# A change to a kernel

A Trainium2 kernel in Tile for eight cores. Each change is traced through the code before it is run; then its result is given, and at the end why.

## The inputs

From the reference program:

~~~python
D_MODEL = 1024
BATCH = 1
SEQ = 1024
DEPTH = 1
SSM_GROUP = 16
SSM_WIDTH = D_MODEL // 2
SSM_GROUPS = SSM_WIDTH // SSM_GROUP
SSM_STATE = 64
CONV_WIDTH = D_MODEL
CONV_K = 3
D_FF = 4 * D_MODEL
NORM_EPS = 1e-6
DT_MIN = 1e-3
DT_MAX = 1e-1
SPLIT_SIZES = (SSM_WIDTH, CONV_WIDTH, CONV_WIDTH, CONV_WIDTH, D_MODEL, D_MODEL)
IN_COLS = sum(SPLIT_SIZES)
SPLIT_POINTS = tuple(int(v) for v in np.cumsum(SPLIT_SIZES)[:-1])
kernel_name = "hybrid_s5_shortconv_gated_block"
~~~

The reference program's inputs, by name, type and shape, before any split over the cores:

~~~text
x: bfloat16 [1, 1024, 1024]
norm_mix_g: bfloat16 [1, 1024]
w_in: bfloat16 [1, 1024, 5632]
b_in: bfloat16 [1, 5632]
lam_re: bfloat16 [1, 32, 64]
lam_im: bfloat16 [1, 32, 64]
log_dt: bfloat16 [1, 32]
ssm_b_re: bfloat16 [1, 32, 64, 16]
ssm_b_im: bfloat16 [1, 32, 64, 16]
ssm_c_re: bfloat16 [1, 32, 16, 64]
ssm_c_im: bfloat16 [1, 32, 16, 64]
ssm_d: bfloat16 [1, 512]
w_glu_a: bfloat16 [1, 512, 1024]
w_glu_b: bfloat16 [1, 512, 1024]
conv_w: bfloat16 [1, 3, 1024]
conv_b: bfloat16 [1, 1024]
w_conv_out: bfloat16 [1, 1024, 1024]
w_out: bfloat16 [1, 1024, 1024]
norm_mlp_g: bfloat16 [1, 1024]
w_ff1: bfloat16 [1, 1024, 4096]
w_ff2: bfloat16 [1, 4096, 1024]
norm_final_g: bfloat16 [1024]
~~~

## The kernel

This version passes the check below. Lines that stand in the diff are not repeated here, as marked.

~~~python
import contextlib
import concourse.bass as bass
import concourse.tile as tile
from concourse import mybir
from concourse.libnrt import (
    PhysicalAddress,
    get_dma_mask_from_physical,
    logical_to_physical_core_id,
)
from concourse.masks import make_identity
BF = mybir.dt.bfloat16
F32 = mybir.dt.float32
AF = mybir.ActivationFunctionType
OP = mybir.AluOpType
POOL = mybir.EngineType.Pool
EPS = 1e-6
# ... lines 17 to 24 stand in the diff
    return {
        "lam_re": (None, every, None),
        "lam_im": (None, every, None),
        "log_dt": (None, every),
        "ssm_b_re": (None, every, None, None),
        "ssm_b_im": (None, every, None, None),
        "ssm_c_re": (None, every, None, None),
        "ssm_c_im": (None, every, None, None),
        "ssm_d": (None, every),
        "conv_w": (None, None, every),
        "conv_b": (None, every),
        "w_ff1": (None, None, "hbm"),
        "w_ff2": (None, "hbm", None),
    }
def _peer(arm, rank):
    lg = arm.logical - arm.logical % 8 + rank
    phys = logical_to_physical_core_id(lg, arm.node_id_4, trn_type="TRN2")
    pa = PhysicalAddress.from_phys(phys)
    return pa, get_dma_mask_from_physical(arm.pa.phys, phys)
def kernel(tc: tile.TileContext, ins: dict, outs: list) -> None:
    nc = tc.nc
# ... lines 46 to 52 stand in the diff
        contextlib.ExitStack() as early_stack,
    ):
        early = early_stack.enter_context(tc.tile_pool(name="early", bufs=1))
        def T(name, shape, dt=BF):
            return (sb if name in KEEP else early).tile(shape, dt, name=name)
# ... lines 58 to 126 stand in the diff
        w_o = T("w_o", [128, 8, 1024])
        w_f1 = T("w_f1", [128, 8, 2048])
        for dst, name in ((w_gb, "w_glu_b"), (w_ga, "w_glu_a")):
            src = ins[name][0].rearrange("(r g a) d -> g r a d", r=8, g=4)
            for gi in range(4):
                sy.dma_start(out=dst[:, gi, :], in_=src[gi])
        for dst, name, n in ((w_co, "w_conv_out", 8), (w_o, "w_out", 8)):
            src = ins[name][0].rearrange("(k p) d -> p k d", p=128)
            for k in range(n):
                sy.dma_start(out=dst[:, k, :], in_=src[:, k, :])
        src = ins["w_ff1"][0].rearrange("(k p) f -> p k f", p=128)
        for q in range(2):
            for k in range(8):
                sy.dma_start(out=w_f1[:, k, 1024 * q : 1024 * q + 1024], in_=src[:, k, 1024 * q : 1024 * q + 1024])
        z_mine = T("z_mine", [128, 4, 128])
        z_all = T("z_all", [128, 4, 128])
        c_mine = T("c_mine", [128, 8, 128])
        c_all = T("c_all", [128, 8, 128])
        g_mine = T("g_mine", [128, 2, 8, 128])
        g_all = T("g_all", [128, 8, 2, 128])
        V0, V1, V2, V3, V4, V5, V6, V7, NK = 0, 9, 18, 26, 34, 42, 50, 51, 52
        kv = T("kv", [128, NK], F32)
        ph = T("ph", [128, NK], F32)
        cidx = T("cidx", [128, 128], F32)
        iota = lambda o, pat, base: g.iota(o, pattern=pat, base=base, channel_multiplier=0, allow_small_or_imprecise_dtypes=True)
        iota(kv[:, 0:18].rearrange("p (a b) -> p a b", a=2), [[0, 2], [1, 9]], 0)
        iota(kv[:, 18:34].rearrange("p (a b) -> p a b", a=2), [[0, 2], [1, 8]], 1)
        iota(kv[:, 34:50].rearrange("p (a b) -> p a b", a=2), [[0, 2], [-1, 8]], 7)
        v.memset(kv[:, 50:52], 1.0)
        iota(cidx[:], [[1, 128]], 0)
        phases = [(0.25, 0.5), (0.5, 0.75), (0.5, 0.25), (0.75, 0.5), (0.25, 0.0), (0.5, 0.25), (0.25, 0.25), (0.0, 0.0)]
        edges = [V0, V1, V2, V3, V4, V5, V6, V7, NK]
        for i, (a, b) in enumerate(phases):
            v.memset(ph[0:64, edges[i] : edges[i + 1]], a)
            v.memset(ph[64:128, edges[i] : edges[i + 1]], b)
        W2PI = 6.28317
        ph2 = T("ph2", [128, 2], F32)
        rb = T("rb", [128, 2], F32)
        v.memset(ph2[:, 0:1], 0.25)
        v.memset(ph2[0:64, 1:2], 0.0)
        v.memset(ph2[64:128, 1:2], 0.5)
        v.tensor_scalar(out=rb[:], in0=ph2[:], scalar1=W2PI, scalar2=None, op0=OP.mult)
        zwin = T("zwin", [128, 4, 240])
        g.memset(zwin[:], 0.0)
        vbuf = T("vbuf", [128, 10, 128])
# ... lines 172 to 202 stand in the diff
                    te.transpose(pt[:, j, :], x_nat[:, t0 + j, 128 * k : 128 * k + 128], ident[:])
                if k % 2 == 0:
                    s.activation(xT[:, k, t0 : t0 + 4, :], pt[:], AF.Copy, scale=g_mix(k))
                else:
                    v.tensor_scalar(out=xT[:, k, t0 : t0 + 4, :], in0=pt[:], scalar1=g_mix(k), scalar2=None, op0=OP.mult)
        fl = lambda t: t[:].rearrange("p a b c -> p (a b c)")
        fl3 = lambda t: t.rearrange("p a b -> p (a b)")
        dt_t = T("dt_t", [128, 4], F32)
        lrdt = T("lrdt", [128, 4], F32)
        theta = T("theta", [128, 4], F32)
        turns = T("turns", [128, 4], F32)
        f1 = T("f1", [128, 4], F32)
        f8 = T("f8", [128, 4], F32)
        f8r = T("f8r", [128, 4], F32)
        cyc = T("cyc", [128, 4, NK], F32)
        cyr = T("cyr", [128, 4, NK], F32)
        ex = T("ex", [128, 4, NK], F32)
        pwr = T("pwr", [128, 4, NK], F32)
        rho = T("rho", [128, 4], F32)
        base = T("base", [128, 4, 128], F32)
        rot = T("rot", [128, 2, 4, 128], F32)
        decay = T("decay", [128, 4, 128], F32)
        wn = T("wn", [128, 4, 8, 16])
        ca = T("ca", [128, 4, 9, 16])
        cas = T("cas", [128, 4, 8, 16])
        def ssm_angles():
            s.activation(dt_t[:], ldt[:], AF.Exp)
            v.tensor_tensor(out=theta[:], in0=lam_im, in1=dt_t[:], op=OP.mult)
            v.tensor_tensor(out=lrdt[:], in0=lam_re, in1=dt_t[:], op=OP.mult)
            v.tensor_scalar(out=turns[:], in0=theta[:], scalar1=1.0 / TWO_PI, scalar2=MAGIC, op0=OP.mult, op1=OP.add)
            v.tensor_scalar(out=turns[:], in0=turns[:], scalar1=-MAGIC, scalar2=None, op0=OP.add)
            C1, C2 = 6.28125, 0.0019350051879882812
            C3 = TWO_PI - C1 - C2
            red = theta
            for c in (C1, C2, C3):
                v.scalar_tensor_tensor(out=red[:], in0=turns[:], scalar=-c, in1=red[:], op0=OP.mult, op1=OP.add)
            v.tensor_scalar(out=f1[:], in0=red[:], scalar1=1.0 / TWO_PI, scalar2=-0.5, op0=OP.mult, op1=OP.max)
            v.tensor_scalar(out=f1[:], in0=f1[:], scalar1=0.5, scalar2=8.0, op0=OP.min, op1=OP.mult)
            v.tensor_scalar(out=f8r[:], in0=f1[:], scalar1=MAGIC, scalar2=None, op0=OP.add)
            v.tensor_scalar(out=f8r[:], in0=f8r[:], scalar1=-MAGIC, scalar2=None, op0=OP.add)
            v.tensor_sub(f8[:], f1[:], f8r[:])
            v.tensor_scalar(out=f1[:], in0=f1[:], scalar1=0.125, scalar2=None, op0=OP.mult)
            bc = lambda t: t[:].unsqueeze(2).to_broadcast([128, 4, NK])
            kb = lambda t: t[:].unsqueeze(1).to_broadcast([128, 4, NK])
            v.tensor_tensor(out=cyc[:], in0=bc(f1), in1=kb(kv), op=OP.mult)
            v.tensor_tensor(out=ex[:], in0=bc(lrdt), in1=kb(kv), op=OP.mult)
            v.tensor_tensor(out=cyc[:], in0=cyc[:], in1=kb(ph), op=OP.add)
            v.tensor_scalar(out=cyr[:], in0=cyc[:], scalar1=MAGIC, scalar2=None, op0=OP.add)
            v.scalar_tensor_tensor(out=cyc[:], in0=cyr[:], scalar=-MAGIC, in1=cyc[:], op0=OP.add, op1=OP.subtract)
            s.activation(ex[:], ex[:], AF.Exp)
            s.activation(rho[:], lrdt[:], AF.Exp, scale=8.0)
            fb = f8[:].unsqueeze(2).to_broadcast([128, 4, 128])
            cb = cidx[:].unsqueeze(1).to_broadcast([128, 4, 128])
            g.tensor_tensor(out=base[:], in0=fb, in1=cb, op=OP.mult)
            s.activation(cyc[:], cyc[:], AF.Sin, scale=-6.2831845)
            v.tensor_tensor(out=pwr[:], in0=cyc[:], in1=ex[:], op=OP.mult)
            for i in range(2):
                e = v if i == 0 else v
                e.tensor_scalar(out=rot[:, i], in0=base[:], scalar1=ph2[:, i : i + 1], scalar2=MAGIC, op0=OP.add, op1=OP.add)
                e.scalar_tensor_tensor(out=rot[:, i], in0=rot[:, i], scalar=-MAGIC, in1=base[:], op0=OP.add, op1=OP.subtract)
                s.activation(rot[:, i], rot[:, i], AF.Sin, scale=-W2PI, bias=rb[:, i : i + 1])
            g.tensor_copy(decay[:], rho[:].unsqueeze(2).to_broadcast([128, 4, 128]))
            g.memset(decay[:, :, 0:1], 0.0)
        def ssm_matrices():
            er = T("er", [128, 4, 2], F32)
            q = T("q", [128, 4, 2], F32)
            q2 = T("q2", [128, 4, 2], F32)
            den = T("den", [128, 4], F32)
            dn2 = T("dn2", [128, 4], F32)
            v.tensor_tensor(out=den[:], in0=lam_re, in1=lam_re, op=OP.mult)
            v.tensor_tensor(out=dn2[:], in0=lam_im, in1=lam_im, op=OP.mult)
            v.tensor_tensor(out=den[:], in0=den[:], in1=dn2[:], op=OP.add)
            v.reciprocal(den[:], den[:])
            v.tensor_scalar(out=pwr[:, :, V6 : V6 + 1], in0=pwr[:, :, V6 : V6 + 1], scalar1=-1.0, scalar2=None, op0=OP.add)
            v.tensor_tensor(out=er[:], in0=pwr[:, :, V6 : V6 + 2], in1=den[:].unsqueeze(2).to_broadcast([128, 4, 2]), op=OP.mult)
            v.tensor_tensor(out=q[:], in0=er[:], in1=lam_re.unsqueeze(2).to_broadcast([128, 4, 2]), op=OP.mult)
            v.tensor_tensor(out=q2[:], in0=er[:], in1=lam_im.unsqueeze(2).to_broadcast([128, 4, 2]), op=OP.mult)
            v.tensor_tensor(out=q[:, :, 0], in0=q[:, :, 0], in1=q2[:, :, 1], op=OP.add)
            v.tensor_tensor(out=q[:, :, 1], in0=q[:, :, 1], in1=q2[:, :, 0], op=OP.subtract)
            bb = T("bb", [128, 2, 4, 16], F32)
            bt = T("bt", [128, 2, 4, 16], F32)
            qb = lambda i: q[:, :, i].unsqueeze(1).unsqueeze(3).to_broadcast([128, 2, 4, 16])
            v.tensor_tensor(out=bb[:], in0=ynat[:], in1=qb(0), op=OP.mult)
            v.tensor_tensor(out=bt[:], in0=ynat[:], in1=qb(1), op=OP.mult)
            v.tensor_tensor(out=bb[:, 0], in0=bb[:, 0], in1=bt[:, 1], op=OP.subtract)
# ... lines 288 to 309 stand in the diff
                te.matmul(ps[:], w_in[:, k, col : col + 128], xT[:, k, 4 * half : 4 * half + 4, :], start=k == 0, stop=k == 7)
            return ps
# ... lines 312 to 338 stand in the diff
                for k in range(8):
                    te.matmul(psu[:, t, :], xT[:, k, t, :], w_in[:, k, 0:64], start=k == 0, stop=k == 7)
            u_nat = T("u_nat", [128, 4, 8, 16])
            v.tensor_tensor(
                out=u_nat[:],
                in0=psu[:].rearrange("p t (g a) -> p g t a", g=4),
                in1=b_u[:].rearrange("p (g a) -> p g a", g=4).unsqueeze(2).to_broadcast([128, 4, 8, 16]),
                op=OP.add,
            )
            ptu = PS("tp", [128, 4, 128], BF, 2)
            for gi in range(4):
                te.transpose(ptu[:, gi, :], u_nat[:, gi].rearrange("p t a -> p (t a)"), ident[:])
            uT = T("uT", [128, 4, 128])
            v.tensor_copy(uT[:], ptu[:])
            wT = T("wT", [128, 4, 128])
            wTs = T("wTs", [128, 4, 128])
            ptw = PS("tp", [128, 4, 128], BF, 2)
            for gi in range(4):
                te.transpose(ptw[:, gi, :], wn[:, gi].rearrange("p t a -> p (t a)"), ident[:])
            v.tensor_copy(wT[:], ptw[:])
            v.tensor_copy(wTs[:, :, 0:64], ptw[:, :, 64:128])
            v.tensor_copy(wTs[:, :, 64:128], ptw[:, :, 0:64])
            dl = T("dl", [128, 4, 128])
            psd = PS("mm", [128, 4, 128], F32, 6)
            for gi in range(4):
                for t in range(8):
                    te.matmul(
                        psd[:, gi, 16 * t : 128],
                        zwin[:, gi, 112 - 16 * t : 240 - 16 * t],
                        ca[:, gi, 0 : 8 - t, :].rearrange("p k a -> p (k a)"),
                        start=t == 0,
                        stop=t == 7,
                    )
            for gi in range(4):
                v.scalar_tensor_tensor(out=dl[:, gi, :], in0=ident[:], scalar=dcol[:, gi : gi + 1], in1=psd[:, gi, :], op0=OP.mult, op1=OP.add)
            psw = PS("mm", [128, 4, 128], F32, 6)
            psx = PS("mm", [128, 4, 128], F32, 6)
            for gi in range(4):
                te.matmul(psw[:, gi, :], wT[:, gi, :], uT[:, gi, :], start=True, stop=True)
            for gi in range(4):
                te.matmul(psx[:, gi, :], wTs[:, gi, :], uT[:, gi, :], start=True, stop=True)
            f3 = lambda t: t.rearrange("p a b -> p (a b)")
            v1 = T("v1", [128, 4, 128], F32)
            v2 = T("v2", [128, 4, 128], F32)
            st = T("st", [128, 4, 128], F32)
            v.tensor_tensor(out=f3(v1[:]), in0=f3(psw[:]), in1=f3(rot[:, 0]), op=OP.mult)
            v.tensor_tensor(out=f3(v2[:]), in0=f3(psx[:]), in1=f3(rot[:, 1]), op=OP.mult)
            v.tensor_tensor(out=f3(v1[:]), in0=f3(v1[:]), in1=f3(v2[:]), op=OP.add)
            v.tensor_tensor_scan(out=f3(st[:]), data0=f3(decay[:]), data1=f3(v1[:]), initial=0.0, op0=OP.mult, op1=OP.add)
            p1 = T("p1", [128, 4, 128])
            p2 = T("p2", [128, 4, 128])
            v.tensor_tensor(out=f3(p1[:]), in0=f3(st[:]), in1=f3(rot[:, 0]), op=OP.mult)
            v.tensor_tensor(out=f3(p2[:]), in0=f3(st[:]), in1=f3(rot[:, 1]), op=OP.mult)
            psy = PS("mm", [128, 4, 128], F32, 6)
            for gi in range(4):
                te.matmul(psy[:, gi, :], dl[:, gi, :], uT[:, gi, :], start=True, stop=False)
                te.matmul(psy[:, gi, 1:128], ca[:, gi, 1:9, :].rearrange("p k a -> p (k a)"), p1[:, gi, 0:127], start=False, stop=False)
                te.matmul(psy[:, gi, 1:128], cas[:, gi].rearrange("p k a -> p (k a)"), p2[:, gi, 0:127], start=False, stop=True)
            s.activation(f3(z_mine[:]), f3(psy[:]), AF.Gelu_apprx_tanh)
            inc = cc.remote_dma_broadcast_einops(z_all[:], z_mine[:], remote_sem=s_z, rearrange="R (S a) g c -> S (R a) g c")
            cc.wait_inc(s_z, inc, acquire=[z_all[:]])
            conv_in(0)
            conv_in(1)
# ... lines 402 to 410 stand in the diff
            gates(1)
            inc = cc.remote_dma_broadcast_einops(g_all[:], g_mine[:], remote_sem=s_g, rearrange="R p i S c -> S p R i c")
            cc.wait_inc(s_g, inc, acquire=[g_all[:]])
            xg = T("xg", [128, 8, 128])
            for b in range(2):
                pt = PS("tp", [128, 4, 128], BF, 2)
                for j in range(4):
                    k = 4 * b + j
                    te.transpose(pt[:, j, :], x_own[:, 0, 128 * k : 128 * k + 128], ident[:])
                for j in range(4):
                    k = 4 * b + j
                    v.tensor_scalar(out=xg[:, k, :], in0=pt[:, j, :], scalar1=g_mlp(k), scalar2=None, op0=OP.mult)
        early_stack.close()
        early = early_stack.enter_context(tc.tile_pool(name="late", bufs=1, reuse_waits="tile"))
        w_f2 = T("w_f2", [128, 16, 1024])
        src = ins["w_ff2"][0].rearrange("(k p) d -> p k d", p=128)
        for k in range(16):
# ... lines 428 to 444 stand in the diff
            for b in range(2):
                psa = PS("mm", [128, 4, 128], F32, 6)
                psb = PS("mm", [128, 4, 128], F32, 6)
                for ps, w in ((psb, w_gb), (psa, w_ga)):
                    for j in range(4):
                        c0 = 512 * b + 128 * j
                        for k in range(4):
                            te.matmul(ps[:, j, :], w[:, k, c0 : c0 + 128], z_all[:, k, :], start=k == 0, stop=k == 3)
                sg = T("sg%d" % b, [128, 4, 128])
                s.activation(f3(sg[:]), f3(psb[:]), AF.Sigmoid)
                a = slice(4 * b, 4 * b + 4)
                v.tensor_tensor(out=sg[:], in0=sg[:], in1=gall[:, a, :], op=OP.mult)
                v.tensor_tensor(out=ya[:, a, :], in0=sg[:], in1=psa[:], op=OP.mult)
            for b in range(2):
                psc = PS("mm", [128, 4, 128], F32, 6)
                for j in range(4):
                    c0 = 512 * b + 128 * j
                    for k in range(8):
                        te.matmul(psc[:, j, :], w_co[:, k, c0 : c0 + 128], c_all[:, k, :], start=k == 0, stop=k == 7)
                a = slice(4 * b, 4 * b + 4)
                yb = T("yb%d" % b, [128, 4, 128], F32)
# ... lines 466 to 477 stand in the diff
                s.activation(mo[:, 4 * b : 4 * b + 4, :], pso[:], AF.Copy)
            for arm in tc.SwitchCoreId([POOL], n=256):
# ... lines 480 to 545 stand in the diff
~~~

## The check

Each version is built for the chip and then run in the instruction-level simulator with its race detector on. The run must end, and the outputs must be finite and agree with the reference within bounds. A version can fail by a data race, a semaphore race, a deadlock, NaN or inf, wrong values, a read of memory that it has not written, or a refusal by the build. The simulator fills memory that was never written with NaN and refuses most reads of bytes that still belong to an earlier tile. Tile gives a tile its slot at its first write; tiles of one tag take their slots in the order in which the code first writes them, while other ready work may be reordered; a deadlock over slots is found when the kernel is built.

## Change 1, to the kernel above

~~~diff
--- before.py
+++ after.py
@@ -17,8 +17,8 @@
 MAGIC = 12582912.0
 TWO_PI = 6.283185307179586
 KEEP = {
-    "x_own", "cols", "g_fin", "w_ga", "w_gb", "w_co", "w_o", "w_f1", "z_mine", "z_all",
-    "c_mine", "c_all", "g_mine", "g_all", "xg", "ident", "pw_exp",
+    "x_own", "cols", "g_fin", "w_ga", "w_gb", "w_co", "w_o", "w_f1", "x_tl", "pairs", "z_mine", "z_all",
+    "c_mine", "c_all", "g_mine", "g_all", "xg", "ident", "sqrt_eps", "colt",
 }
 def input_shard_spec():
     every = ("core_a", "core_b", "hbm")
@@ -46,7 +46,7 @@
     out = outs[0]
     v, s, g, te, sy = nc.vector, nc.scalar, nc.gpsimd, nc.tensor, nc.sync
     pid = sy.partition_id()
-    pid_a = s.partition_id()
+    pid_g = g.partition_id()
     with (
         tc.tile_pool(name="sb", bufs=1) as sb,
         tc.tile_pool(name="ps", bufs=1, space=bass.MemoryType.PSUM) as pp,
@@ -58,69 +58,69 @@
         ident = T("ident", [128, 128])
         make_identity(nc, ident[:])
         pw_exp = T("pw_exp", [128, 4], F32)
+        warm = T("warm", [128, 512])
+        v.memset(warm[:], 0.0)
         v.memset(pw_exp[:], -0.5)
+        psw_ = pp.tile([128, 512], F32, name="mm", tag="mm", bufs=6)
+        for i in range(13):
+            te.matmul(psw_[:], warm[:, 0:128], warm[:], start=True, stop=True)
+        s.activation(warm[:, 0:1], warm[:, 0:1], AF.Exp)
+        pairs = T("pairs", [128, 128], F32)
+        for n in range(2):
+            v.tensor_tensor(out=pairs[:, 64 * n : 64 * n + 64], in0=ident[:, 0:64], in1=ident[:, 64:128], op=OP.add)
+        sqrt_eps = T("sqrt_eps", [128, 1], F32)
+        v.memset(sqrt_eps[:], EPS)
         x_nat = T("x_nat", [128, 8, 1024])
         w_in = T("w_in", [128, 8, 704])
-        NR = 37
-        rows = T("rows", [NR, 128])
+        rows = T("rows", [16, 128])
+        rowt = T("rowt", [21, 128])
         ldt = T("ldt", [128, 4])
         cnat = T("cnat", [64, 2, 2, 64])
         ynat = T("ynat", [128, 2, 4, 16])
         b_u = T("b_u", [128, 64])
         x_own = T("x_own", [128, 1, 1024])
-        g_fin = T("g_fin", [128, 1024])
+        g_fin = T("g_fin", [128, 512])
         xsrc = ins["x"][0].rearrange("(c t) d -> c t d", t=8)
         wsrc = ins["w_in"][0].rearrange("(k p) f -> p k f", p=128)
-        def load_x(t):
-            sy.dma_start(out=x_nat[:, t, :], in_=xsrc[:, t, :])
+        def load_x(t, n=1):
+            sy.dma_start(out=x_nat[:, t : t + n, :], in_=xsrc[:, t : t + n, :])
         load_x(0)
         for i, nm in enumerate(("lam_re", "lam_im")):
             s.dma_start(
-                out=rows[25 + 4 * i : 29 + 4 * i, :].rearrange("g (h n) -> g h n", h=2),
+                out=rows[8 + 4 * i : 12 + 4 * i, :].rearrange("g (h n) -> g h n", h=2),
                 in_=ins[nm][0].unsqueeze(1).to_broadcast([4, 2, 64]),
             )
         s.dma_start(out=ldt[:], in_=ins["log_dt"][0].partition_broadcast(128))
         load_x(1)
+        load_x(2, 2)
         s.dma_start(out=rows[0:8, :], in_=ins["norm_mix_g"][0].rearrange("(k p) -> k p", p=128))
-        load_x(2)
-        sy.dma_start(out=rows[8:16, :], in_=ins["norm_mlp_g"][0].rearrange("(k p) -> k p", p=128))
-        sy.dma_start(
-            out=rows[16:19, :],
-            in_=ins["b_in"][0, 512:3584].rearrange("(i r p) -> i r p", i=3, p=128)[:, bass.ds(pid, 1), :],
-        )
-        load_x(3)
-        sy.dma_start(
-            out=rows[19:21, :],
-            in_=ins["b_in"][0, 3584:5632].rearrange("(r i p) -> i r p", i=2, p=128)[:, bass.ds(pid, 1), :],
-        )
-        sy.dma_start(out=rows[21:24, :], in_=ins["conv_w"][0])
-        sy.dma_start(out=rows[24:25, :], in_=ins["conv_b"][:, :])
-        sy.dma_start(
-            out=rows[33:37, :].rearrange("g (t a) -> g t a", t=8),
-            in_=ins["ssm_d"][0].rearrange("(g a) -> g a", a=16).unsqueeze(1).to_broadcast([4, 8, 16]),
-        )
         sy.dma_start(out=w_in[:, :, 448:704], in_=wsrc[:, :, bass.ds(pid * 256 + 3584, 256)])
-        load_x(4)
-        for i, (cn, bn) in enumerate((("ssm_c_re", "ssm_b_re"), ("ssm_c_im", "ssm_b_im"))):
+        load_x(4, 2)
+        load_x(6, 2)
+        sy.dma_start(out=w_in[:, :, 0:64], in_=wsrc[:, :, bass.ds(pid * 64, 64)])
+        for i, bn in enumerate(("ssm_b_re", "ssm_b_im")):
             for h in range(2):
                 sy.dma_start(out=ynat[64 * h : 64 * h + 64, i, :, :], in_=ins[bn][0].rearrange("g n c -> n g c"))
-        load_x(5)
-        for i, (cn, bn) in enumerate((("ssm_c_re", "ssm_b_re"), ("ssm_c_im", "ssm_b_im"))):
+        for i, cn in enumerate(("ssm_c_re", "ssm_c_im")):
             sy.dma_start(
                 out=cnat[:, i, :, :],
                 in_=ins[cn][0].rearrange("g c n -> (g c) n").unsqueeze(1).to_broadcast([64, 2, 64]),
             )
-        load_x(6)
         sy.dma_start(out=b_u[:], in_=ins["b_in"][0, bass.ds(pid * 64, 64)].partition_broadcast(128))
-        load_x(7)
-        sy.dma_start(out=w_in[:, :, 0:64], in_=wsrc[:, :, bass.ds(pid * 64, 64)])
         for i, base in ((1, 1536), (2, 2560), (0, 512)):
             sy.dma_start(
                 out=w_in[:, :, 64 + 128 * i : 192 + 128 * i],
                 in_=wsrc[:, :, bass.ds(pid * 128 + base, 128)],
             )
         sy.dma_start(out=x_own[:], in_=xsrc[:, bass.ds(pid, 1), :])
-        sy.dma_start(out=g_fin[:], in_=ins["norm_final_g"][:].partition_broadcast(128))
+        x_tl = T("x_tl", [128, 2, 512])
+        for n in range(2):
+            a = slice(512 * n, 512 * n + 512)
+            sy.dma_start(
+                out=x_tl[64 * n : 64 * n + 64, :, :],
+                in_=xsrc[:, bass.ds(pid, 1), a].rearrange("(h q) o d -> q h (o d)", h=2),
+            )
+            sy.dma_start(out=g_fin[64 * n : 64 * n + 64, :], in_=ins["norm_final_g"][a].partition_broadcast(64))
         w_ga = T("w_ga", [128, 4, 1024])
         w_gb = T("w_gb", [128, 4, 1024])
         w_co = T("w_co", [128, 8, 1024])
@@ -172,31 +172,58 @@
         v.memset(vbuf[:, 0:2, 0:1], 0.0)
         def PS(tag, shape, dt, bufs):
             return pp.tile(shape, dt, name=tag, tag=tag, bufs=bufs)
-        cols = T("cols", [128, NR], F32)
-        psr = PS("tp", [128, NR], BF, 2)
-        te.transpose(psr[:], rows[:], ident[0:NR, 0:NR])
+        cols = T("cols", [128, 16], F32)
+        colt = T("colt", [128, 21], F32)
+        psr = PS("tp", [128, 16], BF, 2)
+        te.transpose(psr[:], rows[:], ident[0:16, 0:16])
         v.tensor_copy(cols[:], psr[:])
         g_mix = lambda k: cols[:, k : k + 1]
-        g_mlp = lambda k: cols[:, 8 + k : 9 + k]
-        lam_re, lam_im, dcol = cols[:, 25:29], cols[:, 29:33], cols[:, 33:37]
+        lam_re, lam_im = cols[:, 8:12], cols[:, 12:16]
+        g_mlp = lambda k: colt[:, k : k + 1]
+        tcol = lambda i: colt[:, i : i + 1]
+        dcol = colt[:, 17:21]
+        def tail_params():
+            q = g
+            q.dma_start(
+                out=rowt[11:13, :],
+                in_=ins["b_in"][0, 3584:5632].rearrange("(r i p) -> i r p", i=2, p=128)[:, bass.ds(pid_g, 1), :],
+            )
+            q.dma_start(
+                out=rowt[8:11, :],
+                in_=ins["b_in"][0, 512:3584].rearrange("(i r p) -> i r p", i=3, p=128)[:, bass.ds(pid_g, 1), :],
+            )
+            q.dma_start(
+                out=rowt[17:21, :].rearrange("g (t a) -> g t a", t=8),
+                in_=ins["ssm_d"][0].rearrange("(g a) -> g a", a=16).unsqueeze(1).to_broadcast([4, 8, 16]),
+            )
+            q.dma_start(out=rowt[0:8, :], in_=ins["norm_mlp_g"][0].rearrange("(k p) -> k p", p=128))
+            q.dma_start(out=rowt[13:16, :], in_=ins["conv_w"][0])
+            q.dma_start(out=rowt[16:17, :], in_=ins["conv_b"][:, :])
+            pst = PS("tp", [128, 21], BF, 2)
+            te.transpose(pst[:], rowt[:], ident[0:21, 0:21])
+            v.tensor_copy(colt[:], pst[:])
         xT = T("xT", [128, 8, 8, 128])
         sq = T("sq", [128, 1024])
         sq2 = T("sq2", [128, 1024])
         ssq = T("ssq", [128, 8], F32)
         rstd = T("rstd", [128, 8], F32)
-        def normalise(half):
+        def squares(half):
             t0 = 4 * half
             for t in range(t0, t0 + 4):
                 if t % 2 == 0:
                     s.activation(sq[:], x_nat[:, t, :], AF.Square, accum_out=ssq[:, t : t + 1])
                 else:
                     v.scalar_tensor_tensor(out=sq2[:], in0=x_nat[:, t, :], scalar=1.0, in1=x_nat[:, t, :], op0=OP.mult, op1=OP.mult, accum_out=ssq[:, t : t + 1])
+        def scale(half):
+            t0 = 4 * half
             for p in range(2):
                 a = slice(t0 + 2 * p, t0 + 2 * p + 2)
                 g.tensor_scalar(out=rstd[:, a], in0=ssq[:, a], scalar1=1.0 / 1024, scalar2=EPS, op0=OP.mult, op1=OP.add)
                 g.tensor_tensor(out=rstd[:, a], in0=rstd[:, a], in1=pw_exp[:, 0:2], op=OP.pow)
                 for t in range(t0 + 2 * p, t0 + 2 * p + 2):
                     v.tensor_scalar(out=x_nat[:, t, :], in0=x_nat[:, t, :], scalar1=rstd[:, t : t + 1], scalar2=None, op0=OP.mult)
+        def flip(half):
+            t0 = 4 * half
             for k in range(8):
                 pt = PS("tp", [128, 4, 128], BF, 2)
                 for j in range(4):
@@ -288,22 +315,22 @@
             v.tensor_tensor(out=bb[:, 1], in0=bb[:, 1], in1=bt[:, 0], op=OP.add)
             g.tensor_copy(zwin[0:64, :, 112:128], bb[0:64, 0])
             g.tensor_copy(zwin[64:128, :, 112:128], bb[64:128, 1])
-            def cmul(e, out_t, n, x1, x2, v1, v2, name):
-                t1 = T(name + "1", [128, 4, n, 16], F32)
-                t2 = T(name + "2", [128, 4, n, 16], F32)
+            def cmul(e, out_t, n, x1, x2, v1, v2, name, tag):
+                t1 = early.tile([128, 4, n, 16], F32, name=name + "1", tag=tag + "1", bufs=1)
+                t2 = early.tile([128, 4, n, 16], F32, name=name + "2", tag=tag + "2", bufs=1)
                 for tt, xx, vi in ((t1, x1, v1), (t2, x2, v2)):
                     a = xx.unsqueeze(2).to_broadcast([128, 4, n, 16])
                     b = pwr[:, :, vi : vi + n].unsqueeze(3).to_broadcast([128, 4, n, 16])
                     e.tensor_tensor(out=tt[:], in0=a, in1=b, op=OP.mult)
                 e.tensor_tensor(out=fl(out_t), in0=fl(t1), in1=fl(t2), op=OP.add)
-            cmul(v, wn, 8, bb[:, 0], bb[:, 1], V4, V5, "wn")
+            cmul(v, wn, 8, bb[:, 0], bb[:, 1], V4, V5, "wn", "wn")
             xc = T("xc", [128, 2, 4, 16], F32)
             for i in range(2):
                 pc = PS("tp", [128, 64], BF, 2)
                 te.transpose(pc[:], cnat[:, i].rearrange("p h n -> p (h n)"), ident[0:64, 0:64])
                 v.tensor_copy(xc[:, i].rearrange("p g c -> p (g c)"), pc[:])
-            cmul(g, ca, 9, xc[:, 0], xc[:, 1], V0, V1, "ca")
-            cmul(g, cas, 8, xc[:, 0], xc[:, 1], V2, V3, "cs")
+            cmul(g, ca, 9, xc[:, 0], xc[:, 1], V0, V1, "ca", "ca")
+            cmul(g, cas, 8, xc[:, 0], xc[:, 1], V2, V3, "cs", "ca")
         def project(half, col):
             ps = PS("mm", [128, 512], F32, 6)
             for k in range(8):
@@ -312,27 +339,32 @@
         def gates(half):
             for i in range(2):
                 ps = project(half, 448 + 128 * i)
-                s.activation(g_mine[:, i, 4 * half : 4 * half + 4, :], ps[:].rearrange("p (t c) -> p t c", t=4), AF.Sigmoid, bias=cols[:, 19 + i : 20 + i])
+                s.activation(g_mine[:, i, 4 * half : 4 * half + 4, :], ps[:].rearrange("p (t c) -> p t c", t=4), AF.Sigmoid, bias=tcol(11 + i))
         cg = T("cg", [128, 8, 128])
         cb_ = T("cbg", [128, 8, 128])
         def conv_in(half):
             a = slice(4 * half, 4 * half + 4)
             ps = project(half, 64 + 128)
-            s.activation(cg[:, a, :], ps[:].rearrange("p (t c) -> p t c", t=4), AF.Identity, bias=cols[:, 17:18])
+            s.activation(cg[:, a, :], ps[:].rearrange("p (t c) -> p t c", t=4), AF.Identity, bias=tcol(9))
             ps = project(half, 64 + 256)
-            v.scalar_tensor_tensor(out=vbuf[:, 2 + 4 * half : 6 + 4 * half, :], in0=ps[:].rearrange("p (t c) -> p t c", t=4), scalar=cols[:, 18:19], in1=cg[:, a, :], op0=OP.add, op1=OP.mult)
+            v.scalar_tensor_tensor(out=vbuf[:, 2 + 4 * half : 6 + 4 * half, :], in0=ps[:].rearrange("p (t c) -> p t c", t=4), scalar=tcol(10), in1=cg[:, a, :], op0=OP.add, op1=OP.mult)
             ps = project(half, 64)
-            s.activation(cb_[:, a, :], ps[:].rearrange("p (t c) -> p t c", t=4), AF.Identity, bias=cols[:, 16:17])
+            s.activation(cb_[:, a, :], ps[:].rearrange("p (t c) -> p t c", t=4), AF.Identity, bias=tcol(8))
         with tc.collective(
             replica_groups=[list(range(8))],
             shared_outs=[z_all[:], c_all[:], g_all[:]],
             sems=3,
         ) as cc:
             s_z, s_c, s_g = cc.sems
-            normalise(0)
+            squares(0)
+            scale(0)
+            flip(0)
+            squares(1)
+            scale(1)
             ssm_angles()
-            normalise(1)
+            tail_params()
             gates(0)
+            flip(1)
             ssm_matrices()
             psu = PS("mm", [128, 8, 64], F32, 6)
             for t in range(8):
@@ -402,9 +434,9 @@
             v.tensor_copy(vbuf[:, 0:2, 1:128], vbuf[:, 8:10, 0:127])
             o1 = T("o1", [128, 8, 128], F32)
             o2 = T("o2", [128, 8, 128], F32)
-            v.tensor_scalar(out=o1[:], in0=vbuf[:, 0:8, :], scalar1=cols[:, 21:22], scalar2=cols[:, 24:25], op0=OP.mult, op1=OP.add)
-            v.scalar_tensor_tensor(out=o2[:], in0=vbuf[:, 1:9, :], scalar=cols[:, 22:23], in1=o1[:], op0=OP.mult, op1=OP.add)
-            v.scalar_tensor_tensor(out=o1[:], in0=vbuf[:, 2:10, :], scalar=cols[:, 23:24], in1=o2[:], op0=OP.mult, op1=OP.add)
+            v.tensor_scalar(out=o1[:], in0=vbuf[:, 0:8, :], scalar1=tcol(13), scalar2=tcol(16), op0=OP.mult, op1=OP.add)
+            v.scalar_tensor_tensor(out=o2[:], in0=vbuf[:, 1:9, :], scalar=tcol(14), in1=o1[:], op0=OP.mult, op1=OP.add)
+            v.scalar_tensor_tensor(out=o1[:], in0=vbuf[:, 2:10, :], scalar=tcol(15), in1=o2[:], op0=OP.mult, op1=OP.add)
             v.tensor_tensor(out=c_mine[:], in0=o1[:], in1=cb_[:], op=OP.mult)
             inc = cc.remote_dma_broadcast_einops(c_all[:], c_mine[:], remote_sem=s_c, rearrange="R p S c -> S p R c")
             cc.wait_inc(s_c, inc, acquire=[c_all[:]])
@@ -428,17 +460,16 @@
             sy.dma_start(out=w_f2[:, k, :], in_=src[:, k, :])
         hg = T("hg", [128, 8, 128])
         hg_p = T("hg_p", [128, 8, 128])
-        part = T("part", [128, 1024])
-        part_p = T("part_p", [128, 1024])
-        o_fin = T("o_fin", [128, 1024])
-        rank0 = T("rank0", [128, 8, 1024])
-        g.memset(rank0[:], 0.0)
+        part = T("part", [128, 2, 512])
+        part_p = T("part_p", [128, 2, 512])
+        o_fin = T("o_fin", [128, 2, 512])
+        rank0 = T("rank0", [128, 2, 8, 512])
         with tc.collective(
             replica_groups=[list(range(8))],
             shared_outs=[hg_p[:], part_p[:], rank0[:]],
-            sems=3,
+            sems=4,
         ) as cc:
-            s_h, s_p, s_f = cc.sems
+            s_h, s_p, s_f0, s_f1 = cc.sems
             m_t = T("m_t", [128, 8, 128])
             ya = T("ya", [128, 8, 128], F32)
             gall = g_all[:].rearrange("p r i c -> p (r i) c")
@@ -466,12 +497,15 @@
                 v.tensor_tensor(out=yb[:], in0=psc[:], in1=gall[:, 8 + 4 * b : 12 + 4 * b, :], op=OP.mult)
                 v.tensor_tensor(out=m_t[:, a, :], in0=yb[:], in1=ya[:, a, :], op=OP.add)
             mo = T("mo", [128, 8, 128])
-            for b in range(2):
-                pso = PS("mm", [128, 4, 128], F32, 6)
-                for j in range(4):
-                    c0 = 512 * b + 128 * j
-                    for k in range(8):
-                        te.matmul(pso[:, j, :], w_o[:, k, c0 : c0 + 128], m_t[:, k, :], start=k == 0, stop=k == 7)
+            psos = [PS("mm", [128, 4, 128], F32, 6) for _ in range(2)]
+            for kh in range(2):
+                for b in range(2):
+                    for j in range(4):
+                        c0 = 512 * b + 128 * j
+                        for k in range(4 * kh, 4 * kh + 4):
+                            te.matmul(psos[b][:, j, :], w_o[:, k, c0 : c0 + 128], m_t[:, k, :], start=k == 0 and j == 0, stop=k == 7 and j == 3)
+            for b in range(2):
+                pso = psos[b]
                 for j in range(4):
                     k = 4 * b + j
                     v.scalar_tensor_tensor(out=hg[:, k, :], in0=pso[:, j, :], scalar=g_mlp(k), in1=xg[:, k, :], op0=OP.mult, op1=OP.add)
@@ -480,66 +514,80 @@
                 pa, mask = _peer(arm, (arm.logical % 8) ^ 1)
                 cc.remote_dma(hg_p[:], hg[:], remote_sem=s_h, pid=pa.pnc, routing_id=pa.rid, dma_engine_mask=mask)
                 cc.wait_inc(s_h, mask.bit_count(), acquire=[hg_p[:]])
-            h = T("h", [128, 1024], F32)
-            sq = T("sqh", [128, 1024])
-            pth = PS("tp", [128, 8, 128], BF, 2)
-            for k in range(8):
-                te.transpose(pth[:, k, :], mo[:, k, :], ident[:])
-            v.tensor_tensor(out=h[:], in0=f3(pth[:]), in1=x_own[:, 0, :], op=OP.add)
-            ssq_h = T("ssq_h", [128, 1], F32)
-            inv_h = T("inv_h", [128, 1], F32)
-            s.activation(sq[:], h[:], AF.Square, accum_out=ssq_h[:])
-            v.tensor_scalar(out=inv_h[:], in0=ssq_h[:], scalar1=1.0 / 1024, scalar2=EPS, op0=OP.mult, op1=OP.add)
+            h = T("h", [128, 2, 512], F32)
+            sq = T("sqh", [128, 512])
+            pth = PS("tp", [128, 2, 4, 128], BF, 2)
+            for b in range(2):
+                for n in range(2):
+                    for j in range(4):
+                        te.transpose(pth[64 * n : 64 * n + 64, b, j, :], mo[:, 4 * n + j, 64 * b : 64 * b + 64], ident[:])
+            v.tensor_tensor(out=f3(h[:]), in0=pth[:].rearrange("p a b c -> p (a b c)"), in1=f3(x_tl[:]), op=OP.add)
+            ssq_h = T("ssq_h", [128, 2], F32)
+            inv_h = T("inv_h", [128, 2], F32)
+            for b in range(2):
+                s.activation(sq[:], h[:, b], AF.Square, accum_out=ssq_h[:, b : b + 1])
+            psh = PS("tp", [128, 2], F32, 2)
+            te.matmul(psh[:], pairs[:], ssq_h[:], start=True, stop=True)
+            v.tensor_scalar(out=inv_h[:], in0=psh[:], scalar1=1.0 / 1024, scalar2=EPS, op0=OP.mult, op1=OP.add)
             v.reciprocal(inv_h[:], inv_h[:])
             f_own = T("f_own", [128, 16, 128])
             f_par = T("f_par", [128, 16, 128])
             for src_t, dst_t, nm in ((hg, f_own, "a"), (hg_p, f_par, "b")):
                 for b in range(4):
                     psf = PS("mm", [128, 4, 128], F32, 6)
-                    for j in range(4):
-                        c0 = 512 * b + 128 * j
-                        for k in range(8):
-                            te.matmul(psf[:, j, :], w_f1[:, k, c0 : c0 + 128], src_t[:, k, :], start=k == 0, stop=k == 7)
+                    for kh in range(2):
+                        for j in range(4):
+                            c0 = 512 * b + 128 * j
+                            for k in range(4 * kh, 4 * kh + 4):
+                                te.matmul(psf[:, j, :], w_f1[:, k, c0 : c0 + 128], src_t[:, k, :], start=k == 0 and j == 0, stop=k == 7 and j == 3)
                     a = slice(4 * b, 4 * b + 4)
                     r = early.tile([128, 4, 128], BF, name="relu", tag="relu", bufs=2)
                     s.activation(r[:], psf[:], AF.Relu)
                     v.tensor_tensor(out=dst_t[:, a, :], in0=r[:], in1=r[:], op=OP.mult)
-            def ff2(f_t):
-                pair = []
-                for n in range(2):
-                    ps = PS("mm", [128, 512], F32, 6)
-                    for k in range(16):
-                        te.matmul(ps[:], f_t[:, k, :], w_f2[:, k, 512 * n : 512 * n + 512], start=k == 0, stop=k == 15)
-                    pair.append(ps)
-                return pair
-            pq = ff2(f_par)
-            s.activation(part[:, 0:512], pq[0][:], AF.Copy)
-            s.activation(part[:, 512:1024], pq[1][:], AF.Copy)
+            def ff2(f_t, b):
+                ps = PS("mm", [128, 512], F32, 6)
+                for k in range(16):
+                    for n in range(2):
+                        te.matmul(
+                            ps[64 * n : 64 * n + 64, :],
+                            f_t[:, k, 64 * b : 64 * b + 64],
+                            w_f2[:, k, 512 * n : 512 * n + 512],
+                            start=k == 0,
+                            stop=k == 15,
+                        )
+                return ps
+            for b in range(2):
+                ps = ff2(f_par, b)
+                s.activation(part[:, b, :], ps[:], AF.Copy)
             for arm in tc.SwitchCoreId([POOL], n=256):
                 pa, mask = _peer(arm, (arm.logical % 8) ^ 1)
                 cc.remote_dma(part_p[:], part[:], remote_sem=s_p, pid=pa.pnc, routing_id=pa.rid, dma_engine_mask=mask)
                 cc.wait_inc(s_p, mask.bit_count(), acquire=[part_p[:]])
-            pq = ff2(f_own)
-            v.scalar_tensor_tensor(out=h[:], in0=part_p[:], scalar=inv_h[:], in1=h[:], op0=OP.mult, op1=OP.add)
             ssf = T("ssf", [128, 2], F32)
-            for n in range(2):
-                a = slice(512 * n, 512 * n + 512)
-                v.scalar_tensor_tensor(out=h[:, a], in0=pq[n][:], scalar=inv_h[:], in1=h[:, a], op0=OP.mult, op1=OP.add)
-                s.activation(sq[:, a], h[:, a], AF.Square, accum_out=ssf[:, n : n + 1])
-            rf = T("rf", [128, 1], F32)
-            v.tensor_tensor(out=rf[:], in0=ssf[:, 0:1], in1=ssf[:, 1:2], op=OP.add)
-            g.tensor_scalar(out=rf[:], in0=rf[:], scalar1=1.0 / 1024, scalar2=EPS, op0=OP.mult, op1=OP.add)
-            g.tensor_tensor(out=rf[:], in0=rf[:], in1=pw_exp[:, 0:1], op=OP.pow)
-            v.scalar_tensor_tensor(out=o_fin[:], in0=h[:], scalar=rf[:], in1=g_fin[:], op0=OP.mult, op1=OP.mult)
-            for arm in tc.SwitchCoreId([POOL], n=256):
-                me = arm.logical % 8
-                pa, mask = _peer(arm, 0)
-                cc.remote_dma(rank0[:, me, :], o_fin[:], remote_sem=s_f, pid=pa.pnc, routing_id=pa.rid, dma_engine_mask=mask)
-                if me == 0:
-                    total = 0
-                    for r in range(8):
-                        p = logical_to_physical_core_id(arm.logical + r, arm.node_id_4, trn_type="TRN2")
-                        total += get_dma_mask_from_physical(p, arm.pa.phys).bit_count()
-                    cc.wait_inc(s_f, total, acquire=[rank0[:]])
-        osrc = out[0].rearrange("(c t) d -> c t d", t=8)
-        sy.dma_start(out=osrc, in_=rank0[:])
+            rf = T("rf", [128, 2], F32)
+            for b, s_f in ((0, s_f0), (1, s_f1)):
+                ps = ff2(f_own, b)
+                c = slice(b, b + 1)
+                v.scalar_tensor_tensor(out=h[:, b], in0=part_p[:, b], scalar=inv_h[:, c], in1=h[:, b], op0=OP.mult, op1=OP.add)
+                v.scalar_tensor_tensor(out=h[:, b], in0=ps[:], scalar=inv_h[:, c], in1=h[:, b], op0=OP.mult, op1=OP.add)
+                s.activation(sq[:], h[:, b], AF.Square, accum_out=ssf[:, c])
+                psn = PS("tp", [128, 1], F32, 2)
+                te.matmul(psn[:], pairs[:], ssf[:, c], start=True, stop=True)
+                s.activation(rf[:, c], psn[:], AF.Sqrt, scale=1.0 / 1024, bias=sqrt_eps[:])
+                v.reciprocal(rf[:, c], rf[:, c])
+                v.scalar_tensor_tensor(out=o_fin[:, b], in0=h[:, b], scalar=rf[:, c], in1=g_fin[:], op0=OP.mult, op1=OP.mult)
+                for arm in tc.SwitchCoreId([POOL], n=256):
+                    me = arm.logical % 8
+                    pa, mask = _peer(arm, 0)
+                    cc.remote_dma(rank0[:, b, me, :], o_fin[:, b, :], remote_sem=s_f, pid=pa.pnc, routing_id=pa.rid, dma_engine_mask=mask)
+                    if me == 0:
+                        total = 0
+                        for r in range(8):
+                            p = logical_to_physical_core_id(arm.logical + r, arm.node_id_4, trn_type="TRN2")
+                            total += get_dma_mask_from_physical(p, arm.pa.phys).bit_count()
+                        cc.wait_inc(s_f, total, acquire=[rank0[:, b]])
+        osrc = out[0].rearrange("(b q r) (n d) -> b n q r d", b=2, q=64, n=2)
+        with tc.If(pid == 0):
+            for b in range(2):
+                for n in range(2):
+                    sy.dma_start(out=osrc[b, n], in_=rank0[64 * n : 64 * n + 64, b])
~~~

### Trace

1. The diff, hunk by hunk.
- KEEP: adds `x_tl`, `pairs`, `sqrt_eps`, `colt`; drops `pw_exp`.
- Registers: `pid_a` on `s` becomes `pid_g` on `g`.
- Set-up: `warm`, 13 matmuls into a "mm" tile, `pairs`, `sqrt_eps`; `rows` splits into `rows[16]` and `rowt[21]`; loads are reordered; `g_fin` becomes [128,512]; `x_tl` is new.
- `cols` shrinks to 16, `colt` is new, and `tail_params` loads it from gpsimd.
- `normalise` becomes `squares`, `scale`, `flip`, in a new order.
- `cmul` temporaries share tags "ca1" and "ca2".
- Column indices move in gates, conv_in and the conv taps.
- `part`, `part_p`, `o_fin`, `h` become [128,2,512]; `rank0` becomes [128,2,8,512] and loses its memset; sems go from 3 to 4.
- `psos` and `psf` split k in halves with one start per bank.
- The tail works on 64-token halves; output is stored under `tc.If(pid == 0)`.

2. Is any old name still read? `pid_a` has no use in the printed body. `NR` is gone with its uses. `pw_exp` is read only as `in1=pw_exp[:, 0:2]` in `scale`, before `early_stack.close()`; the late `pow` is replaced by `AF.Sqrt`. `sq` is rebound to "sqh" only after the last `squares` call. Closed.

3. Warm-up. `v.memset(warm[:], 0.0)` precedes the matmuls; each output is [128,512] F32, 2 KiB, one bank, with start and stop true. The Exp write to `warm[:, 0:1]` follows the matmul reads, a tracked write after read. Nothing reads `psw_`, so its slot frees after the last matmul. PSUM holds 6 "mm" and 2 "tp" banks, 8 in all.

4. Loads. x: t=0; t=1; 2-3; 4-5; 6-7: all eight planes. `w_in` columns 0:64, 64:448 and 448:704 are all written. `rows` 0:8 hold the mix gain and 8:12, 12:16 hold lam_re and lam_im, matching `cols[:, 8:12]` and `cols[:, 12:16]`.

5. `rowt`: 0:8 mlp gain, 8:11 conv biases, 11:13 gate biases, 13:16 conv_w, 16 conv_b, 17:21 ssm_d: 21 rows, all written. Old columns 16,17,18 become 8,9,10; 19,20 become 11,12; 21-23 become 13-15; 24 becomes 16; 33:37 becomes 17:21; 8+k becomes k. Each use in the diff agrees. The dynamic slice uses `pid_g`, a gpsimd register, on a gpsimd DMA. The transpose has 21 bf16 columns; by the Trainium skill's PSUM page an odd count zeroes only the half-word after the last element, and nothing reads column 21 of that tile.

6. Is `colt` written before its first read? `tail_params()` stands before `gates(0)`, which takes `bias=tcol(11 + i)`. `g_mlp`, `dcol` and conv come later. `colt` is in KEEP, so the late `g_mlp(k)` is live. Closed.

7. New order. `gates(0)` needs `xT` planes 0-3, written by `flip(0)`. `flip(1)` follows `scale(1)`. The "tp" order is psr, eight tiles, pst, eight tiles, pc. `pst` waits for gpsimd DMAs that wait on no later tile. No cycle.

8. Shared `cmul` tags. ca writes [128,4,9,16] F32, 2304 bytes, into "ca1" and "ca2"; its add reads both; cs then writes 2048 bytes into the same slots. Both chains run on `g` and the second pair's first writes come after the first pair's last reader in the code. The one buffer suffices. Does `ca` itself collide? Its tile is named "ca", not "ca1".

9. Space, per partition. Added: warm 1024, pairs 512, sqrt_eps 4, x_tl 2048, colt 84, rowt 256: 3928. Removed: g_fin 1024, cols 84, the two cs temporaries 4096: 5204. The early total falls by 1276. In the late phase kept tiles grow by about 1.5 KiB and sqh gives back 1 KiB; `w_f2` at 32 KiB plus about 55 KiB of other late tiles with about 102 KiB of kept ones stays near 189 KiB, below 208.

10. `psos`: at kh=0, j=0, k=0 the start clears the bank's bits over 128 partitions. j=1, k=0 has start false, finds its bits clear and overwrites; k=1..3 add. At kh=1, k=4..7 add for each j, and no later start touches the bank. The two b values have separate banks. Could j=1 overtake j=0's start? Its inputs, `w_o[:, 0, :]` and `m_t[:, 0, :]`, become ready with j=0's, and j=0 stands first in the code. `psf` repeats this with `hg[:, 0]` and the same 1024-column part of `w_f1[:, 0]`. Only j=3 carries stop, and the PSUM page says that flag has no effect on hardware. Closed.

11. `pairs[p, m]` is `ident[p, m%64] + ident[p, 64+m%64]`, so 1 exactly when p and m agree modulo 64. `psh[m]` therefore sums both feature halves of a token. Operands are both F32, output F32 in PSUM: legal.

12. Transposes into `pth`, 2*4*128*2 = 2048 bytes, one bank. For n=1, input [128,64] gives output partitions 64:128, a legal column position. `pth[64n+q, b, j, :]` holds token 64b+q, features 512n+128j onward. `x_tl[64n+q, h, :]` is token 64h+q, features 512n onward. They match; all eight (b, j) slices exist for both n.

13. `ff2`: k=0, n=0 starts quadrants 0 and 1; k=0, n=1 starts quadrants 2 and 3 of the same bank. Does the second clear the first? The zero region is the bank times only the quadrants written, so the two groups are independent through k=15. Both use all rows, so they are different column tiles, not the row tiles which the skill says collide. Layout: `ps[64n+q, :]` for half b agrees with `h[:, b]`.

14. Normalisation: `ssf[:, c]` is complete before the pairs matmul; `psn` is the token's total. `AF.Sqrt` with scale 1/1024 and bias EPS, then reciprocal, gives the rsqrt. `sqrt_eps` is a kept, written [128,1] tile. `g_fin` rows 64n onward hold features 512n onward.

15. Final sends. Each half has its own semaphore, `s_f0` or `s_f1`, so b=1 increments cannot meet the b=0 wait. Core 0 waits for b=0 on Pool before sending b=1; peers' b=0 sends need only `s_h` and `s_p` exchanges already passed. No cycle. Each core writes `rank0[:, b, me, :]`, disjoint slices.

16. `rank0` without memset: who writes before the read? On core 0 eight senders fill all eight slices of both halves, and each wait acquires `rank0[:, b]`. `rank0` remains in `shared_outs`, as do `hg_p` and `part_p`, which have no memset either. On other cores it would be unwritten, but the only reader is under `with tc.If(pid == 0)`, and `pid` is a sync-engine value guarding sync DMAs. Those cores now leave `out` unwritten; formerly it got zeros there, which cannot be the wanted answer, so the comparison must rest on core 0. Whether their outputs are also tested for finiteness is not printed.

17. Store: row 8c+r with c=64b+q gives `(b q r)`; `osrc[b, n]` is [64,8,512], like `rank0[64n:64n+64, b]`. All four stores cover 1024 by 1024.

18. No fault follows from the printed lines. The riskiest new access is the read of the unzeroed `rank0`, closed by `cc.wait_inc(s_f, total, acquire=[rank0[:, b]])` together with the `If`. The remaining doubt is the other cores' unwritten output and the builder's handling of the `If`. The forecast is a pass.

Verdict before the run: it passes the check (chance of passing: 76 in 100).

### Result

The version passed the check.

## Why change 1 passed

A near version deadlocked:

~~~text
concourse.bass_interp.DeadlockException: Deadlock detected!
Core 0, ins I-786, BassTilePoolBoundary (release boundary of pool early) from kernel.py::455 deadlocked waiting for instruction I-1033, InstTensorScalarPtr from kernel.py::511 to complete in instruction I-786
Core 0, ins I-786, BassTilePoolBoundary (release boundary of pool early) from kernel.py::455 deadlocked waiting for instruction I-1035, InstTensorScalarPtr from kernel.py::511 to complete in instruction I-786
Core 0, ins I-786, BassTileP
~~~

From that version to this one:

~~~diff
--- before.py
+++ after.py
@@ -19,5 +19,5 @@
 KEEP = {
     "x_own", "cols", "g_fin", "w_ga", "w_gb", "w_co", "w_o", "w_f1", "x_tl", "pairs", "z_mine", "z_all",
-    "c_mine", "c_all", "g_mine", "g_all", "xg", "ident", "sqrt_eps",
+    "c_mine", "c_all", "g_mine", "g_all", "xg", "ident", "sqrt_eps", "colt",
 }
 def input_shard_spec():
@@ -504,5 +504,5 @@
                         c0 = 512 * b + 128 * j
                         for k in range(4 * kh, 4 * kh + 4):
-                            te.matmul(psos[b][:, j, :], w_o[:, k, c0 : c0 + 128], m_t[:, k, :], start=k == 0 and j == 0, stop=k == 7)
+                            te.matmul(psos[b][:, j, :], w_o[:, k, c0 : c0 + 128], m_t[:, k, :], start=k == 0 and j == 0, stop=k == 7 and j == 3)
             for b in range(2):
                 pso = psos[b]
@@ -540,5 +540,5 @@
                             c0 = 512 * b + 128 * j
                             for k in range(4 * kh, 4 * kh + 4):
-                                te.matmul(psf[:, j, :], w_f1[:, k, c0 : c0 + 128], src_t[:, k, :], start=k == 0 and j == 0, stop=k == 7)
+                                te.matmul(psf[:, j, :], w_f1[:, k, c0 : c0 + 128], src_t[:, k, :], start=k == 0 and j == 0, stop=k == 7 and j == 3)
                     a = slice(4 * b, 4 * b + 4)
                     r = early.tile([128, 4, 128], BF, name="relu", tag="relu", bufs=2)
~~~

The place that could most easily have broken is the lifetime of `colt`. `T` puts a tile in `sb` only if its name is in `KEEP`; any other tile goes to `early`, which `early_stack.close()` releases. The change moves the MLP gains into `colt` through `g_mlp = lambda k: colt[:, k : k + 1]`. That column is still read after the close, by the `v.scalar_tensor_tensor` that writes `hg` with `scalar=g_mlp(k)`. Listing "colt" in `KEEP` keeps the tile outside the released pool.

The near version lacks that entry. Its message names the "release boundary of pool early" (I-786), waiting for InstTensorScalarPtr I-1033 and I-1035. Counting lines from the printed hunks puts those two at the `hg` statement. The boundary cannot pass until `colt`'s last readers finish. Those readers write `hg`, a tile of the pool opened only after the boundary, so the cycle cannot open. The message does not name `colt`, but the entry is the differing line that touches this lifetime.

In the kernel before the change the same gains sat in `cols`, which `KEEP` already listed. The deciding rule comes from the code and the message: a pool's release waits for every accessor of its tiles.

On a chip. No chip run of this version is shown, and a pass in the simulator leaves that open.

The trace in hindsight. The forecast was right. Step 6 decided it: "`colt` is in KEEP, so the late `g_mlp(k)` is live".

Step 15 is false: "Core 0 waits for b=0 on Pool before sending b=1". By default `cc.wait_inc` executes nothing and holds no engine; later accesses to `rank0[:, b]` on that core wait for the count. Its finding of no cycle stands.

The sums in steps 5, 8 and 9 recount correctly: 21 rows, 2304 and 2048 bytes, 3928 against 5204, about 189 KiB.

Step 10 guesses that ready matmuls keep code order. Step 16 guesses that the comparison rests on core 0. The pass settles, for the simulator, that the unwritten outputs elsewhere and the `If` are accepted.

To carry over. When parameters move into a new tile in a kernel that closes a pool midway, list every read of the tile, through lambdas too, and check that a tile read after the close is allocated in a pool that outlives it.
